# A change to a kernel

A Trainium2 kernel in raw Bass. Each change is traced through the code before it is run; then its result is given, and at the end why.

## The inputs

From the reference program:

~~~python
D_MODEL = 1024
BATCH = 1
SEQ = 256
DEPTH = 2
GRID_W = 64
CTX_LEN = 256
N_MIXERS = 2
N_ATTN_LAYERS = (DEPTH + 1) // 2
N_LRU_LAYERS = DEPTH // 2
HEAD_DIM = 64
N_HEADS = 16
N_KV_HEADS = 4
GROUP = N_HEADS // N_KV_HEADS
WINDOW = 128
ATTN_BLOCK = 128
ROPE_THETA = 10000.0
D_RNN = 1280
LRU_BLOCKS = 16
LRU_BLOCK_W = D_RNN // LRU_BLOCKS
CONV_W = 4
CONV_LEFT = 2
LRU_C = 8.0
N_EXPERTS = 64
TOP_K = 8
N_GROUPS = 8
TOPK_GROUPS = 4
D_EXPERT = 256
ROUTED_SCALE = 2.5
MOE_BLOCK = 128
RMS_EPS = 1e-6
kernel_name = 'hybrid_swa_sink_rglru_moe_dit'
~~~

The reference program's inputs, by name, type and shape:

~~~text
x: float32 [1, 256, 1024]
c: float32 [1, 1024]
ctx: float32 [1, 256, 1024]
c_ctx: float32 [1024]
ada_w: float32 [2, 1024, 6144]
ada_b: float32 [2, 6144]
norm1_g: float32 [2, 1024]
norm2_g: float32 [2, 1024]
attn_w_qkv: float32 [1, 1024, 1536]
attn_w_o: float32 [1, 1024, 1024]
attn_sink: float32 [1, 16]
lru_w_in: float32 [1, 1024, 2560]
lru_conv_w: float32 [1, 4, 1280]
lru_conv_b: float32 [1, 1280]
lru_wa: float32 [1, 2, 16, 80, 80]
lru_ba: float32 [1, 2, 1280]
lru_wx: float32 [1, 2, 16, 80, 80]
lru_bx: float32 [1, 2, 1280]
lru_lam: float32 [1, 2, 1280]
lru_w_out: float32 [1, 1280, 1024]
moe_router_w: float32 [2, 1024, 64]
moe_router_bias: float32 [2, 64]
moe_w_gate: float32 [2, 64, 1024, 256]
moe_w_up: float32 [2, 64, 1024, 256]
moe_w_down: float32 [2, 64, 256, 1024]
shared_w_gate: float32 [2, 1024, 256]
shared_w_up: float32 [2, 1024, 256]
shared_w_down: float32 [2, 256, 1024]
final_g: float32 [1024]
~~~

## The kernel

This version passes the check below. Parts that the changes do not touch are left out, as marked.

~~~python
import math
import concourse.bass as bass
from concourse import mybir
from contextlib import ExitStack
F32 = mybir.dt.float32
BF16 = mybir.dt.bfloat16
F32R = mybir.dt.float32r
I32 = mybir.dt.int32
U32 = mybir.dt.uint32
ALU = mybir.AluOpType
ACT = mybir.ActivationFunctionType
AX = mybir.AxisListType
P = 128
D = 1024
KD = D // P
# ... lines 16 to 18 left out
LAT_TILES = SEQ // P
TILES = TOK // P
# ... lines 21 to 23 left out
GRID_W = 64
# ... lines 25 to 29 left out
QD = HEADS * HD
# ... lines 31 to 41 left out
EXPERTS = 64
TOPK = 8
# ... lines 44 to 46 left out
FE = 256
KF = FE // P
# ... lines 49 to 51 left out
DEST, GAIN = 1, 2
# ... lines 53 to 57 left out
NBMAX = max_blocks(TILES) + 12
# ... lines 59 to 67 left out
class Chain:
    def __init__(self, eng, sem):
        self.eng, self.sem, self.n = eng, sem, 0
# ... lines 71 to 76 left out
class Core:
    def __init__(self, nc, stack, ins, table, out):
        self.nc, self.stack, self.ins, self.out = nc, stack, ins, out
        self.table_dram = table
        self.mod_rows = nc.dram_tensor("mod_rows", (2, 2, NMOD * D), F32, kind="Internal").ap()
        self.h2_rows = nc.dram_tensor("h2_rows", (TOK, D), F32, kind="Internal").ap()
        self.y_rows = nc.dram_tensor("y_rows", (TOK * TOPK, D), F32, kind="Internal").ap()
        self.mod_layer = 0
        self.sems = []
    def sem(self, name):
        self.sems.append(self.nc.alloc_semaphore(name=name))
        return self.sems[-1]
# ... lines 89 to 94 left out
    def mod_slots(self, first, n):
        return self.mods[:, first:first + n, :] if first < 8 else self.mods_rest[:, first - 8:first - 8 + n, :]
    def mod(self, t, m):
        return self.mod_slots(MOD_SLOT[self.mod_layer][t // LAT_TILES][m], 1)[:, 0, :]
    def mod_source(self, layer, stream, a, b):
        rows = self.mod_rows[layer, stream, a * D:b * D]
        return rows.partition_broadcast(P).rearrange("p (m d) -> p m d", d=D)
    def field(self, name, rows=P):
        a, b = FIELD[name]
        return self.table[0:rows, a:b]
# ... lines 105 to 116 stand in the diff
        part = self.groups[n][1]
        return {0: (slice(64, 128), "norm1_g", 2), 2: (slice(0, 64), "norm2_g", 0)}.get(part)
    def smalls(self):
        return sum(4 + (2 if self.scaled(n) else 0) for n in range(len(self.groups)))
    def load_small(self, q):
        ins = self.g.ins
        for n, (layer, part) in enumerate(self.groups):
            for j in range(self.TILES):
                c0 = part * self.W + j * 512
                q.dma_start(self.row[32 * j:32 * j + 32, n, :], ins["ada_b"][layer, c0:c0 + 512].partition_broadcast(32)).then_inc(self.small, 16)
            if self.scaled(n):
                _, name, first = self.scaled(n)
                for j in range(2):
                    rows = slice(32 * (first + j), 32 * (first + j) + 32)
                    q.dma_start(self.gains[rows, :], ins[name][layer, j * 512:j * 512 + 512].partition_broadcast(32)).then_inc(self.small, 16)
    def load(self, q, m):
        n, k = divmod(m, KD)
        layer, part = self.groups[n]
# ... lines 135 to 146 stand in the diff
        last.then_inc(self.used, 1)
    def finish(self, dve, n):
        dve.wait_ge(self.small, 16 * self.smalls())
        dve.wait_ge(self.used, KD * (n + 1))
        dve.tensor_tensor(self.row[:, n, :], self.g.ps[:, self.bank, :], self.row[:, n, :], ALU.add).then_inc(self.added, 1)
        dve.wait_ge(self.added, n + 1)
        if self.scaled(n):
            r = self.scaled(n)[0]
            dve.scalar_tensor_tensor(self.row[r, n, :], self.row[r, n, :], 1.0, self.gains[r, :], ALU.add, ALU.mult).then_inc(self.ready, 1)
        else:
            dve.sem_inc(self.ready, 1)
    def store(self, q, n):
        layer, part = self.groups[n]
        q.wait_ge(self.ready, n + 1)
        for s in range(2):
            for j in range(self.TILES):
                c0 = part * self.W + j * 512
                q.dma_start(self.g.mod_rows[layer, s:s + 1, c0:c0 + 512], self.row[32 * j + s:32 * j + s + 1, n, :]).then_inc(self.stored, 16)
    def wait_stored(self, q, n):
        q.wait_ge(self.stored, 16 * 2 * self.TILES * (n + 1))
def ada_phase(g):
    nc, ins = g.nc, g.ins
    with ExitStack() as st:
# ... lines 170 to 176 stand in the diff
        with nc.Block() as block:
            @block.sync
            def _(sp):
                sp.dma_start(craw[:, 0, :], ins["c"].rearrange("o (p k) -> p (o k)", k=KD)).then_inc(c_ready, 16)
# ... lines 181 to 194 left out
            def _(act):
                act.wait_ge(c_ready, 32)
                act.wait_ge(cs_clear, 1)
                for s in range(2):
                    act.activation(g.cs[:, :, s], craw[:, s, :], ACT.Silu).then_inc(c_silu, 1)
# ... lines 200 to 217 left out
                dve.tensor_copy(g.before_bf[:], g.field("before"))
# ... lines 219 to 224 left out
class NormRows:
    def __init__(self, g, tag, shift, gain):
        self.g, self.shift, self.gain = g, shift, gain
        self.squared, self.rooted = g.sem(tag + "_squared"), g.sem(tag + "_rooted")
        self.steps, self.ready = g.sem(tag + "_steps"), g.sem(tag + "_ready")
    def act(self, act, t):
# ... lines 231 to 233 left out
        act.activation(g.root[:, t:t + 1], g.sumsq[:, t:t + 1], ACT.Sqrt, bias=g.eps[:, 0:1], scale=1.0 / D).then_inc(self.rooted, 1)
    def dve(self, dve, t):
# ... lines 236 to 239 left out
        rows = dve.scalar_tensor_tensor(h, g.x[:, t, :], g.rstd[:, t:t + 1], self.gain(t), ALU.mult, ALU.mult)
        if self.shift is None:
            rows.then_inc(self.ready, 1)
            return
        rows.then_inc(self.steps, 1)
        dve.wait_ge(self.steps, 2 * t + 2)
        dve.tensor_tensor(h, h, self.shift(t), ALU.add).then_inc(self.ready, 1)
def qkv_phase(g, qT, kT, v):
# ... lines 248 to 252 left out
    with ExitStack() as st:
        sb = lambda n, s, d=F32: st.enter_context(nc.sbuf_tensor(n, s, d))
# ... lines 255 to 262 left out
        ada = AdaGroups(g, "ada1", [(0, 1), (0, 2)], 5, [wide(g.mods[:, 0:2, :]), wide(g.mods[:, 2:4, :]), wide(g.h[:, 2:4, :])],
                        g.h[:, 1, :].rearrange("p (n c) -> p n c", c=512), g.h[:, 0, 512:1024])
# ... lines 265 to 283 left out
        with nc.Block() as block:
            @block.sync
            def _(sp):
                src = ins["attn_w_qkv"][0].rearrange("(p k) n -> p k n", k=KD)
                for n, (c, k0, k1) in enumerate(parts):
# ... lines 289 to 291 left out
                    if c < NCH - 2:
                        half, a = divmod(c, 2)
                        for s in range(2):
                            c0 = half * HALF_Q + s * (HALF_Q // 2) + a * (CH // 2)
                            sp.dma_start(w[:, c % 2, k0:k1, s * (CH // 2):(s + 1) * (CH // 2)],
                                         src[:, k0:k1, c0:c0 + CH // 2]).then_inc(done, 16)
# ... lines 298 to 404 left out
            def _(pe):
# ... lines 406 to 435 left out
                for m, (kind, i) in enumerate(chunks):
                    if m >= 2:
                        pe.wait_ge(turned_a if m % 2 else turned_v, m // 2)
                    for t in range(TILES):
                        src = qk[:, t, (QD if kind == "k" else 0) + i * P:(QD if kind == "k" else 0) + (i + 1) * P]
                        last = pe.transpose(g.ps[:, 6 + m % 2, t * P:(t + 1) * P], src, g.ident)
                    last.then_inc(turned, 1)
def attention_phase(g, qT, kT, v, o):
# ... lines 444 to 449 left out
    with ExitStack() as st:
        sb = lambda n, s, d=F32: st.enter_context(nc.sbuf_tensor(n, s, d))
# ... lines 452 to 463 left out
        with nc.Block() as block:
# ... lines 465 to 546 left out
            def _(act):
                def copy(w):
# ... lines 549 to 552 left out
                    act.activation(probT[:, w % 2, k0:TOK], g.ps[:, T_BANK + w % 2, k0:TOK], ACT.Copy).then_inc(evac_a, 1)
# ... lines 554 to 572 left out
def project_phase(g, tag, w_dram, kp, nk, tiles, srcT=None, src=None, spare=None):
    rows = kp if srcT is None else srcT.shape[0]
    nc = g.nc
    with ExitStack() as st:
        sb = lambda n, s, d=F32: st.enter_context(nc.sbuf_tensor(n, s, d))
        w = sb(tag + "_w", [rows, nk, D])
        if srcT is None:
            srcT = sb(tag + "_srcT", [P, KD, tiles * P])
        gated = src[:, 0:2, :] if src is not None else sb(tag + "_gated", [P, 2, D])
        WG = 2
        late_mods = MOD_LOADS1[2:] if g.mod_layer else []
        mod_in = g.sem(tag + "_mod_in")
        w_ready = [g.sem(f"{tag}_w_ready{i}") for i in range(nk // WG)]
        turned, done, h_stored = g.sem(tag + "_turned"), g.sem(tag + "_done"), g.sem(tag + "_h_stored")
        hturned, hT_done = g.sem(tag + "_hturned"), g.sem(tag + "_hT_done")
        g.h_stored, g.h_stores = h_stored, tiles
# ... lines 589 to 595 stand in the diff
            bufs = [qs[:, 4 * m:4 * m + 4, :].rearrange("p m c -> p (m c)") for m in range(2)] + [ks[:].rearrange("p a b c -> p (a b c)")]
            ada = AdaGroups(g, "ada2", [(1, 0)], 2, bufs, vs[:, 0:2, :].rearrange("p a b -> p (a b)")[:, None, :],
                            vs[:, 2:4, :].rearrange("p a b -> p (a b)"))
        with nc.Block() as block:
            def pad(eng, first):
                for i in range(first, nk // WG, 2):
                    eng.memset(w[64:rows, WG * i:WG * (i + 1), :], 0.0).then_inc(padded[first], 1)
            @block.gpsimd
            def _(pool):
                if rows > kp:
# ... lines 606 to 613 left out
            def _(sp):
                for i in range(nk // WG):
                    if rows > kp:
                        sp.wait_ge(padded[i % 2], i // 2 + 1)
                    sp.dma_start(w[0:kp, WG * i:WG * (i + 1), :], w_dram[:, WG * i:WG * (i + 1), :]).then_inc(w_ready[i], 16)
# ... lines 619 to 659 left out
            def _(act):
                for dst, stream, r0, r1 in late_mods:
                    act.dma_start(g.mod_slots(dst, r1 - r0), g.mod_source(g.mod_layer, stream, r0, r1)).then_inc(mod_in, 16)
                if src is not None:
                    for t in range(tiles):
                        act.wait_ge(turned, t + 1)
                        act.activation(srcT[:, 0:KD // 2, t * P:(t + 1) * P],
                                       g.ps[:, 0, :].rearrange("p (k c) -> p k c", c=P), ACT.Copy).then_inc(turned_a, 1)
                def rows_turned(t):
                    act.wait_ge(hturned, t + 1)
                    for b in range(2):
                        act.activation(g.hT[:, 4 * b:4 * b + 4, t * P:(t + 1) * P],
                                       g.ps[:, b, :].rearrange("p (k c) -> p k c", c=P), ACT.Copy).then_inc(hT_done, 1)
# ... lines 673 to 705 left out
class Routes:
    def __init__(self, sb, layer, tiles):
        n = f"l{layer}_"
        self.slot = sb(n + "slot", [P, tiles, EXPERTS])
        self.entry = sb(n + "entry", [P, tiles, EXPERTS, 3 * PIECES], BF16)
        self.expert = sb(n + "expert", [1, NBMAX], I32)
        self.count = sb(n + "count", [1, 1], I32)
class ExpertWeights:
    def __init__(self, g, sb, layer):
        ins, tag = g.ins, f"m{layer}_"
        self.wgu = g.mods[:].rearrange("p m d -> p (m d)").rearrange("p (q a k f) -> p q a k f", q=2, a=2, f=FE)
        self.wd = sb(tag + "wd", [P, 2, KF, D])
        self.wgu_in = [g.sem(f"{tag}wgu_in{q}") for q in range(2)]
        self.wd_in = [g.sem(f"{tag}wd_in{q}") for q in range(2)]
        self.gate_up_w = [ins[n][layer].rearrange("e (p k) f -> e p k f", k=KD) for n in ("moe_w_gate", "moe_w_up")]
        self.down_w = ins["moe_w_down"][layer].rearrange("e (p j) d -> e p j d", j=KF)
# ... lines 722 to 730 left out
class PairWeights:
    def __init__(self, g, sb, layer):
        ins, tag = g.ins, f"m{layer}_"
        self.wgu = sb(tag + "wgu", [P, 2, 2, 2, KD, FE])
        self.wd = sb(tag + "wd", [P, 2, KF, D])
        self.gate_in, self.up_in = ([g.sem(f"{tag}{n}_in{q}") for q in range(2)] for n in ("gate", "up"))
        self.down_in = g.sem(f"{tag}down_in")
        self.gate_w, self.up_w = (ins[n][layer].rearrange("e (p k) f -> e p k f", k=KD) for n in ("moe_w_gate", "moe_w_up"))
        self.down_w = ins["moe_w_down"][layer].rearrange("e (p j) d -> e p j d", j=KF)
# ... lines 740 to 754 left out
def route_phase(g, layer, tiles, routes, weights):
    nc, ins = g.nc, g.ins
    tag = f"r{layer}"
    E, S = EXPERTS, slots_of(tiles)
    full = tiles * P // S
    with ExitStack() as st:
        sb = lambda n, s, d=F32: st.enter_context(nc.sbuf_tensor(f"{tag}_{n}", s, d))
        sem = lambda n: g.sem(f"{tag}_{n}")
# ... lines 763 to 765 left out
        wd = sb("wd", [P, KF, D])
        rbias = sb("rbias", [P, E])
        act_g = g.h[:, 0, :].rearrange("p (t f) -> p t f", f=FE)
        hid = g.h[:, 1, :].rearrange("p (t f) -> p t f", f=FE)
        hidT = sb("hidT", [P, 2, KF, P])
# ... lines 771 to 791 left out
        w_in, wgu_in, wd_in = sem("w_in"), sem("wgu_in"), sem("wd_in")
        routed, scored, gu_done, silued, hid_s = sem("routed"), sem("scored"), sem("gu_done"), sem("silued"), sem("hid_s")
        turned, hidT_s, y_done, gated_s = sem("hid_turned"), sem("hidT_s"), sem("y_done"), sem("gated_s")
        chain_s, masks, pos_done, nblk_s, ends = sem("chain"), sem("masks"), sem("pos_done"), sem("nblk_s"), sem("ends")
        covers_s, owners, blkstart_s, xadd = sem("covers_s"), sem("owners"), sem("blkstart_s"), sem("xadd")
        GU, POS, ROUTER = 2, 6, 7
        Y = (0, 2 if tiles == TILES else 4)
        ENDS, COUNT = (5 if tiles == TILES else 2), TILES * E
        with nc.Block() as block:
# ... lines 801 to 864 left out
            def _(act):
                act.wait_ge(routed, 1)
                act.activation(score[:], g.ps[:, ROUTER, 0:tiles * E].rearrange("p (t e) -> p t e", e=E), ACT.Sigmoid).then_inc(scored, 1)
                for t in range(tiles):
                    act.wait_ge(gu_done, t + 1)
                    act.activation(act_g[:, t, :], g.ps[:, GU + t, 0:FE], ACT.Silu).then_inc(silued, 1)
                for t in range(tiles):
                    act.wait_ge(turned, t + 1)
                    if t >= 2:
                        act.wait_ge(y_done, t - 1)
                    act.activation(hidT[:, t % 2, :, :], g.ps[:, ROUTER, 0:FE].rearrange("p (j c) -> p j c", c=P), ACT.Copy).then_inc(hidT_s, 1)
            @block.vector
            def _(dve):
                chain = Chain(dve, chain_s)
                def hidden(t):
                    dve.wait_ge(silued, t + 1)
                    dve.tensor_tensor(hid[:, t, :], act_g[:, t, :], g.ps[:, GU + t, FE:2 * FE], ALU.mult).then_inc(hid_s, 1)
                def shared_out(t):
                    dve.wait_ge(y_done, t + 1)
# ... lines 884 to 897 left out
                dve.wait_ge(w_in, 32)
# ... lines 899 to 971 left out
def expert_phase(g, layer, tiles, routes, weights):
    nc, ins = g.nc, g.ins
    tag = f"m{layer}"
    S = slots_of(tiles)
    last_token, last_row = tiles * P - 1, tiles * P * TOPK - 1
    with ExitStack() as st:
        sb = lambda n, s, d=F32: st.enter_context(nc.sbuf_tensor(f"{tag}_{n}", s, d))
        sem = lambda n: g.sem(f"{tag}_{n}")
        wgu, wd, wgu_in, wd_in = weights.wgu, weights.wd, weights.wgu_in, weights.wd_in
        xg = [g.h[0:S, q, :] for q in range(2)]
        CHUNKS = 4
        KC = KD // CHUNKS
        TURN_AT, SLOTS_AT, LATE = 1, 2, 3
        w_hi = sb("w_hi", [P, 2, 2, KD, FE], F32R)
        w_lo = sb("w_lo", [P, 2, 2, KD, FE], F32R)
        x_hi = sb("x_hi", [P, 2, KD, S], F32R)
        x_lo = sb("x_lo", [P, 2, KD, S], F32R)
        onehot = sb("onehot", [P, 2, tiles, S], BF16)
# ... lines 990 to 1005 stand in the diff
        def owner(eng, b):
            return eng.value_load(routes.expert[0:1, bass.ds(b, 1)], min_val=0, max_val=EXPERTS - 1)
        def after_wait(eng):
            eng.sem_inc(issue, 1)
        with nc.Block() as block:
            @block.sync
            def _(sp):
                def gate_up(i, q):
                    b = 2 * i + q
                    e = owner(sp, b)
                    sp.wait_ge(lo_s, CHUNKS * b - CHUNKS)
                    after_wait(sp)
                    weights.gate_up(sp, e, q)
                def down(i, q):
                    b = 2 * i + q
                    e = owner(sp, b)
                    sp.wait_ge(y_done, b - 1)
                    after_wait(sp)
                    weights.down(sp, e, q)
                final = last_pair(sp)
# ... lines 1026 to 1032 left out
                down(final, 0)
                down(final, 1)
            @block.gpsimd
            def _(pool):
                def gather(i, q):
                    b = 2 * i + q
                    pool.wait_ge(idx_s, b + 1)
                    if not (isinstance(i, int) and i == 0):
                        pool.wait_ge(xT_turned, b - 1)
                    after_wait(pool)
                    pool.indirect_dma_start(xg[q], None, g.h2_rows[0:tiles * P, :], bass.IndirectOffsetOnAxis(ap=gidx[q][:, 0:1], axis=0),
# ... lines 1044 to 1051 stand in the diff
                                            bounds_check=last_row, oob_is_err=False).then_inc(scattered[q], 16)
                for q in range(2):
                    pool.memset(xg[q], 0.0).then_inc(zeroed, 1)
                pool.wait_ge(zeroed, 2)
                final = last_pair(pool)
# ... lines 1057 to 1062 left out
                with pool.Fori(1, final + 1) as i:
# ... lines 1064 to 1068 left out
                for q in range(2):
                    pool.wait_ge(scattered[q], 16 * final + 16)
                    after_wait(pool)
                    pool.wait_ge(gathered[q], 16 * final + (32 if q else 48))
                    after_wait(pool)
            @block.tensor
            def _(pe):
                def slots(i, q):
# ... lines 1077 to 1081 left out
                    for t in range(tiles):
                        last = pe.matmul(g.ps[0:S, MB + q, 0:3 * PIECES], onehot[:, q, t, :],
                                         routes.entry[:, t, bass.ds(e, 1), :].rearrange("p o c -> p (o c)"),
                                         start=(t == 0), stop=(t == tiles - 1))
                    last.then_inc(meta_done, 1)
                def turn_tokens(i, q, first=False):
                    b = 2 * i + q
                    pe.wait_ge(gathered[q], 16 * (i + 1))
                    if not first:
                        pe.wait_ge(x_split, 2 * b)
                    after_wait(pe)
                    for k in range(KD):
                        last = pe.transpose(g.ps[:, XB + k // 4, (k % 4) * S:(k % 4 + 1) * S], xg[q][:, k::KD], g.ident[0:S, 0:S])
                    last.then_inc(xT_turned, 1)
# ... lines 1096 to 1111 stand in the diff
                    pe.wait_ge(x_split, 2 * b + 2)
                    if not first:
                        pe.wait_ge(hid_s, b)
                    for c in range(CHUNKS):
                        pe.wait_ge(lo_s, CHUNKS * b + (c + 1))
                        after_wait(pe)
                        for k in range(KC * c, KC * (c + 1)):
                            for n, (x, w) in enumerate(((x_hi, w_hi), (x_lo, w_hi), (x_hi, w_lo))):
                                last = pe.matmul(g.ps[0:S, GU, :].rearrange("p (a f) -> p a f", a=2), x[:, q, k, :],
                                                 w[:, q, :, k, :], start=(k == 0 and n == 0), stop=(k == KD - 1 and n == 2))
                        last.then_inc(chunk_used, 1)
                        if c == TURN_AT:
                            turn_tokens(i + q, 1 - q)
                        if c == SLOTS_AT:
                            slots(i + 1 + q, 1 - q)
                    if not first:
                        down(i - 1 + q, 1 - q, 0, first=(isinstance(i, int) and i == 0 and q == 1))
# ... lines 1129 to 1134 stand in the diff
                    last.then_inc(hid_turned, 1)
                    if not first:
# ... lines 1137 to 1144 stand in the diff
                with pe.Fori(1, final + 1) as i:
                    step(i, 0)
                    step(i, 1)
                for j in range(KF):
                    down(final, 1, j)
            @block.scalar
            def _(act):
                def tokens(i, q):
                    b = 2 * i + q
                    act.wait_ge(xT_turned, b + 1)
                    for n in range(2):
                        act.activation(x_hi[:, q, 4 * n:4 * n + 4, :], g.ps[:, XB + n, 0:4 * S].rearrange("p (k c) -> p k c", c=S), ACT.Copy).then_inc(x_high, 1)
                def split_high(i, q, chunks, first=False):
                    b = 2 * i + q
                    if 0 in chunks:
                        act.wait_ge(wgu_in[q], 32 * (i + 1))
                        if not first:
                            act.wait_ge(chunk_used, CHUNKS * b - CHUNKS)
# ... lines 1163 to 1174 stand in the diff
                    if split:
                        split_high(i + q, 1 - q, range(LATE), first=peeled and q == 0)
                    tokens(i + q, 1 - q)
# ... lines 1178 to 1194 stand in the diff
                step(1, 0, wait_y=False)
                step(1, 1)
                with act.Fori(2, final) as i:
                    step(i, 0)
# ... lines 1199 to 1205 stand in the diff
                    b = 2 * i + q
                    e = owner(dve, b)
                    if wait:
                        dve.wait_ge(meta_done, b - 1)
                    dve.scalar_tensor_tensor(onehot[:, q, :, :], routes.slot[:, :, bass.ds(e, 1)].to_broadcast([P, tiles, S]),
                                             g.table[:, bass.ds(b + FIELD[f"negbase{layer}"][0], 1)],
                                             g.field("iota")[:, None, 0:S].to_broadcast([P, tiles, S]),
                                             ALU.add, ALU.is_equal).then_inc(onehot_s, 1)
                def indices(i, q, wait=True):
                    b = 2 * i + q
                    dve.wait_ge(meta_done, b + 1)
                    if wait:
                        dve.wait_ge(gathered[q], 16 * i)
                    pieces = g.ps[0:S, MB + q, 0:3 * PIECES]
                    dve.tensor_reduce(meta[:, bass.ds(b, 1), :].rearrange("p o c -> p (o c)"), pieces.rearrange("p (c m) -> p c m", m=PIECES),
                                      AX.X, ALU.add).then_inc(meta_v, 1)
                    dve.wait_ge(meta_v, b + 1)
                    dve.tensor_scalar(gidx[q][:], meta[:, bass.ds(b, 1), 0], FAR, None, ALU.add).then_inc(idx_s, 1)
                def tokens(i, q):
                    b = 2 * i + q
                    dve.wait_ge(xT_turned, b + 1)
                    for n in range(2):
                        ks = slice(4 * n, 4 * n + 4)
                        dve.wait_ge(x_high, 2 * b + (n + 1))
                        dve.tensor_tensor(x_lo[:, q, ks, :], g.ps[:, XB + n, 0:4 * S].rearrange("p (k c) -> p k c", c=S),
                                          x_hi[:, q, ks, :].bitcast(F32), ALU.subtract).then_inc(x_split, 1)
                def split_low(i, q, chunks):
                    b = 2 * i + q
                    for c in chunks:
# ... lines 1235 to 1247 stand in the diff
                        split_low(i + q, 1 - q, range(LATE))
                    tokens(i + q, 1 - q)
                    indices(i + 1 + q, 1 - q)
                    first = isinstance(i, int) and i == 0 and q == 0
                    dve.wait_ge(silued, b + 1)
# ... lines 1253 to 1274 stand in the diff
                step(1, 0, first_y=True)
                step(1, 1)
                with dve.Fori(2, final) as i:
                    step(i, 0)
# ... lines 1279 to 1285 stand in the diff
    S = slots_of(tiles)
    last_token, last_row = tiles * P - 1, tiles * P * TOPK - 1
    half = (slice(0, S), slice(S, 2 * S))
    with ExitStack() as st:
        sb = lambda n, s, d=F32: st.enter_context(nc.sbuf_tensor(f"{tag}_{n}", s, d))
        sem = lambda n: g.sem(f"{tag}_{n}")
        wgu, wd = weights.wgu, weights.wd
        xg, ysb = g.h[:, 0, :], g.h[:, 2, :]
        xT = sb("xT", [P, KD, P])
        onehot = sb("onehot", [P, tiles, P], BF16)
        meta = sb("meta", [P, NBMAX // 2, 3])
        gidx = sb("gidx", [P, 1], U32)
        sidx = sb("sidx", [P, 1], U32)
        act_g = sb("act_g", [P, FE])
        hid = sb("hid", [P, FE])
        hidT = sb("hidT", [P, KF, P])
        gathered, scattered, zeroed, issue = sem("gathered"), sem("scattered"), sem("zeroed"), sem("issue")
        onehot_s, meta_done, meta_v, idx_s = sem("onehot_s"), sem("meta_done"), sem("meta_v"), sem("idx_s")
        xT_turned, xT_a, xT_v = sem("xT_turned"), sem("xT_a"), sem("xT_v")
        gate_done, up_done, silued, hid_s = sem("gate_done"), sem("up_done"), sem("silued"), sem("hid_s")
        hid_turned, hidT_s, y_done = sem("hid_turned"), sem("hidT_s"), sem("y_done")
        y_a, y_v, sidx_s = sem("y_a"), sem("y_v"), sem("sidx_s")
        GU, YB, XB, HB, MB = 0, 1, 3, 5, 6
# ... lines 1309 to 1316 left out
        with nc.Block() as block:
            @block.sync
            def _(sp):
                def gate_up(before, q):
# ... lines 1321 to 1323 left out
                    sp.sem_inc(issue, 1)
# ... lines 1325 to 1327 left out
                    sp.sem_inc(issue, 1)
                    for s in range(2):
                        weights.up(sp, experts[s], q, s)
                def down(i):
                    experts = [owner(sp, 2 * i + s) for s in range(2)]
                    sp.wait_ge(y_done, i)
                    sp.sem_inc(issue, 1)
# ... lines 1335 to 1346 left out
            def _(pool):
                def gather(i):
# ... lines 1349 to 1351 left out
                    pool.sem_inc(issue, 1)
                    pool.indirect_dma_start(xg, None, g.h2_rows[0:tiles * P, :], bass.IndirectOffsetOnAxis(ap=gidx[:, 0:1], axis=0),
                                            bounds_check=last_token, oob_is_err=False).then_inc(gathered, 16)
                def scatter(i):
                    pool.wait_ge(y_a, i + 1)
                    pool.wait_ge(y_v, i + 1)
                    pool.wait_ge(sidx_s, i + 1)
                    pool.sem_inc(issue, 1)
                    pool.indirect_dma_start(g.y_rows[0:tiles * P * TOPK, :], bass.IndirectOffsetOnAxis(ap=sidx[:, 0:1], axis=0), ysb, None,
                                            bounds_check=last_row, oob_is_err=False).then_inc(scattered, 16)
                pool.memset(xg, 0.0).then_inc(zeroed, 1)
                pool.wait_ge(zeroed, 1)
# ... lines 1364 to 1374 left out
                pool.sem_inc(issue, 1)
                pool.wait_ge(gathered, 32 * turns + 48)
                pool.sem_inc(issue, 1)
            @block.tensor
            def _(pe):
# ... lines 1380 to 1390 left out
                def turn_tokens(i):
                    pe.wait_ge(gathered, 16 * i + 16)
                    if not peeled(i):
                        pe.wait_ge(xT_a, i)
                        pe.wait_ge(xT_v, i)
                    pe.sem_inc(issue, 1)
                    for k in range(KD):
                        last = pe.transpose(g.ps[:, XB + k // 4, (k % 4) * P:(k % 4 + 1) * P], xg[:, k::KD], g.ident)
                    last.then_inc(xT_turned, 1)
                def project(q, r, a, loaded, done):
                    pe.wait_ge(loaded[q], 32 * r + 32)
                    pe.sem_inc(issue, 1)
# ... lines 1403 to 1442 left out
            def _(act):
                def tokens(i):
                    act.wait_ge(xT_turned, i + 1)
                    act.activation(xT[:, 0:4, :], g.ps[:, XB, :].rearrange("p (k c) -> p k c", c=P), ACT.Copy).then_inc(xT_a, 1)
# ... lines 1447 to 1465 left out
            def _(dve):
# ... lines 1467 to 1476 left out
                def indices(i):
                    dve.wait_ge(meta_done, i + 1)
                    if not peeled(i):
                        dve.wait_ge(gathered, 16 * i)
                    for s in range(2):
                        pieces = g.ps[half[s], MB, 9 * s:9 * s + 9]
                        dve.tensor_reduce(meta[half[s], bass.ds(i, 1), :].rearrange("p o c -> p (o c)"),
                                          pieces.rearrange("p (c m) -> p c m", m=PIECES), AX.X, ALU.add).then_inc(meta_v, 1)
                    dve.wait_ge(meta_v, 2 * i + 2)
                    last = dve.tensor_scalar(gidx[:], meta[:, bass.ds(i, 1), 0], FAR, None, ALU.add)
                    last.then_inc(idx_s, 1)
                def tokens(i):
                    dve.wait_ge(xT_turned, i + 1)
                    dve.tensor_copy(xT[:, 4:8, :], g.ps[:, XB + 1, :].rearrange("p (k c) -> p k c", c=P)).then_inc(xT_v, 1)
# ... lines 1491 to 1515 left out
def combine_phase(g, layer, tiles):
# ... lines 1517 to 1519 left out
    KH = TOPK // 2
    jobs = [(t, part) for t in range(tiles) for part in range(2)]
    with ExitStack() as st:
        sb = lambda n, s, d=F32: st.enter_context(nc.sbuf_tensor(f"{tag}_{n}", s, d))
        rows = sb("rows", [P, 4, KH, D])
# ... lines 1525 to 1528 left out
        src = g.y_rows[0:tiles * P * TOPK, :].rearrange("(t p k) d -> t p k d", p=P, k=TOPK)
# ... lines 1530 to 1592 left out
def lru_in_phase(g, par, uc, gate, hsum):
    nc, ins = g.nc, g.ins
    CH = 320
    CB_BLOCKS = CH // RW
# ... lines 1597 to 1599 left out
    with ExitStack() as st:
        sb = lambda n, s, d=F32: st.enter_context(nc.sbuf_tensor(n, s, d))
# ... lines 1602 to 1615 left out
        done, evac, turned, padded = g.sem("li_done"), g.sem("li_evac"), g.sem("li_turned"), g.sem("li_padded")
# ... lines 1617 to 1622 left out
        for n, (i, t) in enumerate(jobs):
            if 1 <= i <= U:
                per_job = CB_BLOCKS // (TILES if i < U else LAT_TILES)
                first = CB_BLOCKS * (i - 1) + per_job * t
# ... lines 1627 to 1630 left out
        with nc.Block() as block:
            @block.sync
            def _(sp):
                src = ins["lru_w_in"][0].rearrange("(p k) n -> p k n", k=KD)
# ... lines 1635 to 1763 left out
def lru_scan_phase(g, par, uc, gate, hsum):
# ... lines 1765 to 1768 left out
    groups = [range(sum(sizes[:i]), sum(sizes[:i + 1])) for i in range(len(sizes))]
    SLOTS = 2 * max(sizes)
    GB = 3
    with ExitStack() as st:
        sb = lambda n, s, d=F32: st.enter_context(nc.sbuf_tensor("ls_" + n, s, d))
        sem = lambda n: g.sem("ls_" + n)
# ... lines 1775 to 1786 left out
        w_in, wa_padded = [sem("w_in0"), sem("w_in1")], sem("wa_padded")
        w_done, zs, ln_s, chain_s = sem("w_done"), sem("zs"), sem("ln_s"), sem("chain")
        rates, halved, sig, bus, exps, sqs, omts, roots, scans = (sem(n) for n in ("rates", "halved", "sig", "bus", "exps", "sqs", "omts", "roots", "scans"))
        gturned, gated, acts, padded = sem("gturned"), sem("gated"), sem("acts"), sem("padded")
        lam = par[:, LAM * RB:(LAM + 2) * RB]
        arow, again = sb("ada_row", [P, 2, 512]), sb("ada_gains", [P, 512])
        bufs = [part.rearrange("p m d -> p (m d)") for part in (g.mods[:, 4:6, :], g.mods[:, 6:8, :], g.x[:, LAT_TILES:TILES, :])]
        ada = AdaGroups(g, "ada3", [(1, 1), (1, 2)], 7, bufs, arow, again)
# ... lines 1795 to 1938 left out
def backbone(nc, ins, table, out):
    with ExitStack() as stack:
        g = Core(nc, stack, ins, table, out)
        sb = lambda n, s, d=F32: stack.enter_context(nc.sbuf_tensor(n, s, d))
# ... lines 1943 to 1948 left out
        g.ps = stack.enter_context(nc.psum_tensor("ps", [P, 8, 512], F32))
# ... lines 1950 to 1955 left out
        with ExitStack() as layer:
            g.mods_rest = layer.enter_context(nc.sbuf_tensor("mods_rest", [P, 4, D], F32))
# ... lines 1958 to 2002 left out
def shape_table():
# ... lines 2004 to 2031 left out
    row = (tok // GRID_W).astype(f)[:, None] * inv
# ... lines 2033 to 2039 left out
def kernel(**inputs):
# ... lines 2041 to 2046 left out
    for name in _INS:
        a = _np.ascontiguousarray(inputs[name])
        arrays[f"in_{name}"] = a
        ins[name] = nc.dram_tensor(f"in_{name}", a.shape, _mybir.dt.from_np(a.dtype), kind="ExternalInput").ap()
    arrays["in_table"] = shape_table()
    table = nc.dram_tensor("in_table", arrays["in_table"].shape, F32, kind="ExternalInput").ap()
# ... lines 2053 to 2056 left out
~~~

## The check

Each version is built for the chip and then run in the instruction-level simulator with its race detector on. The run must end, and the outputs must be finite and agree with the reference within bounds. A version can fail by a data race, a semaphore race, a deadlock, NaN or inf, wrong values, a read of memory that it has not written, or a refusal by the build. The simulator fills memory that was never written with NaN and refuses most reads of bytes that still belong to an earlier tile. The race detector takes semaphore waits and drains, with what follows from them, as order. Queue order serves between TensorE's matmuls and transposes, except in the row-tile case below; on another engine it does not order a compute instruction's write after an earlier compute instruction's read, whatever the distance. It also counts as data races, when nothing orders them, two engines on one PSUM bank and 32-partition quadrant, reads included; two matmuls from different row tiles of one tiling mode into one bank and quadrant; and two Pool instructions in which different Q7 cores both read or both write the same 16 partitions, the cores being counted from each operand's start partition. A wait on an engine's compute instruction covers its earlier compute instructions. Most reads of SBUF or PSUM bytes last written under another tensor's name are refused, padding included.

## Change 1, to the kernel above

~~~diff
--- before.py
+++ after.py
@@ -105,12 +105,12 @@
 class AdaGroups:
     W = 2 * D
     TILES = 4
-    def __init__(self, g, tag, groups, bank, w, row, gains):
-        self.g, self.groups, self.bank, self.bufs = g, groups, bank, len(w)
+    def __init__(self, g, tag, groups, bank, w, row, gains, share=1):
+        self.g, self.groups, self.bank, self.bufs, self.share = g, groups, bank, len(w), share
         self.count = len(groups) * KD
         self.w, self.row, self.gains = w, row, gains
         bufs = self.bufs
-        self.w_in = [g.sem(f"{tag}_w_in{i}") for i in range(bufs)]
+        self.w_in = [g.sem(f"{tag}_w_in{i}") for i in range(bufs // share)]
         self.small, self.used, self.added = g.sem(tag + "_small"), g.sem(tag + "_used"), g.sem(tag + "_added")
         self.ready, self.stored = g.sem(tag + "_ready"), g.sem(tag + "_stored")
     def scaled(self, n):
@@ -135,12 +135,12 @@
         if m >= self.bufs:
             q.wait_ge(self.used, m - self.bufs + 1)
         src = self.g.ins["ada_w"][layer].rearrange("(p k) n -> p k n", k=KD)[:, k, part * self.W:(part + 1) * self.W]
-        q.dma_start(self.w[m % self.bufs], src).then_inc(self.w_in[m % self.bufs], 16)
+        q.dma_start(self.w[m % self.bufs], src).then_inc(self.w_in[m % self.bufs // self.share], 16)
     def project(self, pe, m):
         n, k = divmod(m, KD)
         if k == 0 and n:
             pe.wait_ge(self.added, n)
-        pe.wait_ge(self.w_in[m % self.bufs], 16 * (m // self.bufs + 1))
+        pe.wait_ge(self.w_in[m % self.bufs // self.share], 16 * self.share * (m // self.bufs + 1))
         for j in range(self.TILES):
             last = pe.matmul(self.g.ps[32 * j:32 * j + 32, self.bank, :], self.g.cs[:, k, :], self.w[m % self.bufs][:, j * 512:(j + 1) * 512],
                              start=(k == 0), stop=(k == KD - 1))
@@ -170,7 +170,7 @@
         sb = lambda n, s, d=F32: st.enter_context(nc.sbuf_tensor(n, s, d))
         craw = sb("ada_craw", [P, 2, KD])
         wbuf, arow, again = sb("ada0_w", [P, KD, 2 * D]), sb("ada0_row", [P, 1, 512]), sb("ada0_gains", [P, 512])
-        ada = AdaGroups(g, "ada0", [(0, 0)], 0, [wbuf[:, m, :] for m in range(KD)], arow, again)
+        ada = AdaGroups(g, "ada0", [(0, 0)], 0, [wbuf[:, m, :] for m in range(KD)], arow, again, share=2)
         c_ready, c_silu, cs_clear = g.sem("ada_c_ready"), g.sem("ada_c_silu"), g.sem("ada_cs_clear")
         mod_in, x_in, consts = g.sem("mod_in0"), g.sem("x_in"), g.sem("consts")
         norm = NormRows(g, "n1", lambda t: g.mod(t, SH1), lambda t: g.mod(t, SC1))
@@ -589,7 +589,7 @@
         norm = NormRows(g, tag + "_n2", lambda t: g.mod(t, SH2), lambda t: g.mod(t, SC2))
         turned_a, turned_v = g.sem(tag + "_turned_act"), g.sem(tag + "_turned_dve")
         gated_s, added = g.sem(tag + "_gated_s"), g.sem(tag + "_added")
-        padded = [g.sem(f"{tag}_padded{i}") for i in range(2)]
+        padded = [g.sem(f"{tag}_padded{i}") for i in range(2)] if rows > kp else []
         ada = None
         if spare:
             qs, ks, vs = spare
@@ -990,16 +990,18 @@
         meta = sb("meta", [S, NBMAX, 3])
         gidx = [sb(f"gidx{q}", [S, 1], U32) for q in range(2)]
         sidx = [sb(f"sidx{q}", [S, 1], U32) for q in range(2)]
-        act_g = sb("act_g", [S, FE])
-        hid = sb("hid", [S, FE])
-        hidT = sb("hidT", [P, 2, KF, S])
+        act_g, hid = g.mods_rest[0:S, 0, 0:FE], g.mods_rest[0:S, 0, FE:2 * FE]
+        hidT = g.mods_rest[:, 0, 2 * FE:2 * FE + 2 * S].rearrange("p (q c) -> p q c", q=2)
+        hidT_hi, hidT_lo = sb("hidT_hi", [P, 2, S], F32R), sb("hidT_lo", [P, 2, S], F32R)
+        wd_hi, wd_lo = sb("wd_hi", [P, D], F32R), sb("wd_lo", [P, D], F32R)
         ysb = [g.h[0:S, 2 + q, :] for q in range(2)]
         pair = lambda n: [sem(n + "0"), sem(n + "1")]
         gathered, scattered = pair("gathered"), pair("scattered")
         onehot_s, meta_done, idx_s, xT_turned, x_high, x_split = (sem(n) for n in ("onehot_s", "meta_done", "idx_s", "xT_turned", "x_high", "x_split"))
         silued, hid_s, hid_turned, hidT_s = (sem(n) for n in ("silued", "hid_s", "hid_turned", "hidT_s"))
-        y_done, y_a, y_v, sidx_s, zeroed, issue, meta_v = (sem(n) for n in ("y_done", "y_a", "y_v", "sidx_s", "zeroed", "issue", "meta_v"))
+        y_done, y_copied, sidx_s, zeroed, issue, meta_v = (sem(n) for n in ("y_done", "y_copied", "sidx_s", "zeroed", "issue", "meta_v"))
         hi_s, lo_s, chunk_used = (sem(n) for n in ("hi_s", "lo_s", "chunk_used"))
+        hidT_high, hidT_split, wd_hi_s, wd_lo_s, first_down = (sem(n) for n in ("hidT_high", "hidT_split", "wd_hi_s", "wd_lo_s", "first_down"))
         GU, YB, XB, HB, MB = 0, 1, 3, 5, 6
         def last_pair(eng):
             return (eng.value_load(routes.count[0:1, 0:1], min_val=EXPERTS - 3, max_val=max_blocks(tiles) - 3) >> 1) + 1
@@ -1044,8 +1046,7 @@
                                             bounds_check=last_token, oob_is_err=False).then_inc(gathered[q], 16)
                 def scatter(i, q):
                     b = 2 * i + q
-                    pool.wait_ge(y_a, b + 1)
-                    pool.wait_ge(y_v, b + 1)
+                    pool.wait_ge(y_copied, b + 1)
                     pool.wait_ge(sidx_s, b + 1)
                     after_wait(pool)
                     pool.indirect_dma_start(g.y_rows[0:tiles * P * TOPK, :], bass.IndirectOffsetOnAxis(ap=sidx[q][:, 0:1], axis=0), ysb[q], None,
@@ -1096,16 +1097,19 @@
                 def down(i, q, j, first=False):
                     b = 2 * i + q
                     if j == 0:
-                        pe.wait_ge(hidT_s, b + 1)
-                        pe.wait_ge(wd_in[q], 16 * (i + 1))
+                        pe.wait_ge(hidT_split, b + 1)
+                        pe.wait_ge(wd_lo_s, b + 1)
                         if not first:
-                            pe.wait_ge(y_a, b)
-                            pe.wait_ge(y_v, b)
+                            pe.wait_ge(y_copied, b)
+                        for m, (h, w) in enumerate(((hidT_hi, wd_hi), (hidT_hi, wd_lo), (hidT_lo, wd_hi))):
+                            for n in range(2):
+                                last = pe.matmul(g.ps[0:S, YB + n, :], h[:, q, :], w[:, n * 512:(n + 1) * 512], start=(m == 0), stop=False)
+                        last.then_inc(first_down, 1)
+                        return
+                    pe.wait_ge(hidT_s, b + 1)
                     for n in range(2):
-                        last = pe.matmul(g.ps[0:S, YB + n, :], hidT[:, q, j, :], wd[:, q, j, n * 512:(n + 1) * 512],
-                                         start=(j == 0), stop=(j == KF - 1))
-                    if j == KF - 1:
-                        last.then_inc(y_done, 1)
+                        last = pe.matmul(g.ps[0:S, YB + n, :], hidT[:, q, :], wd[:, q, j, n * 512:(n + 1) * 512], start=False, stop=True)
+                    last.then_inc(y_done, 1)
                 def step(i, q):
                     b = 2 * i + q
                     first = isinstance(i, int) and i == 0 and q == 0
@@ -1129,6 +1133,7 @@
                     pe.wait_ge(hid_s, b + 1)
                     if not first:
                         pe.wait_ge(hidT_s, b)
+                        pe.wait_ge(hidT_split, b)
                     after_wait(pe)
                     for j in range(KF):
                         last = pe.transpose(g.ps[:, HB, j * S:(j + 1) * S], hid[:, j::KF], g.ident[0:S, 0:S])
@@ -1137,8 +1142,8 @@
                         down(i - 1 + q, 1 - q, 1)
                 slots(0, 0)
                 slots(0, 1)
+                turn_tokens(0, 0, first=True)
                 slots(1, 0)
-                turn_tokens(0, 0, first=True)
                 final = last_pair(pe)
                 step(0, 0)
                 step(0, 1)
@@ -1163,12 +1168,18 @@
                     for c in chunks:
                         k = slice(KC * c, KC * (c + 1))
                         act.activation(w_hi[:, q, :, k, :], wgu[:, q, :, k, :], ACT.Copy).then_inc(hi_s, 1)
-                def y_half(i, q, wait=True):
+                def down_high(i, q):
+                    b = 2 * i + q
+                    act.wait_ge(wd_in[q], 16 * (i + 1))
+                    if not (isinstance(i, int) and i == 0 and q == 0):
+                        act.wait_ge(first_down, b)
+                    act.activation(wd_hi[:], wd[:, q, 0, :], ACT.Copy).then_inc(wd_hi_s, 1)
+                def copy_y(i, q, wait=True):
                     b = 2 * i + q
                     act.wait_ge(y_done, b + 1)
                     if wait:
                         act.wait_ge(scattered[q], 16 * i)
-                    act.activation(ysb[q][:, 0:512], g.ps[0:S, YB, :], ACT.Copy).then_inc(y_a, 1)
+                    act.activation(ysb[q], g.ps[0:S, YB:YB + 2, :].rearrange("p a b -> p (a b)"), ACT.Copy).then_inc(y_copied, 1)
                 def step(i, q, wait_y=True, split=True):
                     b = 2 * i + q
                     peeled = isinstance(i, int) and i == 0
@@ -1178,17 +1189,20 @@
                     act.wait_ge(chunk_used, CHUNKS * (b + 1))
                     if not (peeled and q == 0):
                         act.wait_ge(hid_s, b)
-                    act.activation(act_g[:], g.ps[0:S, GU, 0:FE], ACT.Silu).then_inc(silued, 1)
+                    act.activation(act_g, g.ps[0:S, GU, 0:FE], ACT.Silu).then_inc(silued, 1)
                     if split:
                         split_high(i + q, 1 - q, range(LATE, CHUNKS))
                     act.wait_ge(hid_turned, b + 1)
                     if not peeled:
                         act.wait_ge(y_done, b - 1)
-                    act.activation(hidT[:, q, :, :], g.ps[:, HB, 0:KF * S].rearrange("p (j c) -> p j c", c=S), ACT.Copy).then_inc(hidT_s, 1)
+                    act.activation(hidT_hi[:, q, :], g.ps[:, HB, 0:S], ACT.Copy).then_inc(hidT_high, 1)
+                    act.activation(hidT[:, q, :], g.ps[:, HB, S:2 * S], ACT.Copy).then_inc(hidT_s, 1)
+                    down_high(i, q)
                     if not (peeled and q == 0):
-                        y_half(i - 1 + q, 1 - q, wait=wait_y)
-                split_high(0, 0, range(CHUNKS), first=True)
+                        copy_y(i - 1 + q, 1 - q, wait=wait_y)
+                split_high(0, 0, range(LATE), first=True)
                 tokens(0, 0)
+                split_high(0, 0, range(LATE, CHUNKS), first=True)
                 final = last_pair(act)
                 step(0, 0)
                 step(0, 1, wait_y=False)
@@ -1199,7 +1213,7 @@
                     step(i, 1)
                 step(final, 0)
                 step(final, 1, split=False)
-                y_half(final, 1)
+                copy_y(final, 1)
             @block.vector
             def _(dve):
                 def pick(i, q, wait=True):
@@ -1235,13 +1249,17 @@
                         k = slice(KC * c, KC * (c + 1))
                         dve.wait_ge(hi_s, CHUNKS * b + (c + 1))
                         dve.tensor_tensor(w_lo[:, q, :, k, :], wgu[:, q, :, k, :], w_hi[:, q, :, k, :].bitcast(F32), ALU.subtract).then_inc(lo_s, 1)
-                def y_half(i, q, wait=True):
+                def row_index(i, q, wait=True):
                     b = 2 * i + q
                     if wait:
                         dve.wait_ge(scattered[q], 16 * i)
                     dve.tensor_scalar(sidx[q][:], meta[:, bass.ds(b, 1), DEST], FAR, None, ALU.add).then_inc(sidx_s, 1)
-                    dve.wait_ge(y_done, b + 1)
-                    dve.tensor_copy(ysb[q][:, 512:D], g.ps[0:S, YB + 1, :]).then_inc(y_v, 1)
+                def down_low(i, q):
+                    b = 2 * i + q
+                    dve.wait_ge(hidT_high, b + 1)
+                    dve.tensor_tensor(hidT_lo[:, q, :], g.ps[:, HB, 0:S], hidT_hi[:, q, :].bitcast(F32), ALU.subtract).then_inc(hidT_split, 1)
+                    dve.wait_ge(wd_hi_s, b + 1)
+                    dve.tensor_tensor(wd_lo[:], wd[:, q, 0, :], wd_hi[:].bitcast(F32), ALU.subtract).then_inc(wd_lo_s, 1)
                 def step(i, q, first_y=False, split=True):
                     b = 2 * i + q
                     if split:
@@ -1253,22 +1271,24 @@
                     dve.wait_ge(meta_v, b + 1)
                     if not first:
                         dve.wait_ge(hid_turned, b)
-                    dve.scalar_tensor_tensor(hid[:], act_g[:], meta[:, bass.ds(b, 1), GAIN], g.ps[0:S, GU, FE:2 * FE],
+                    dve.scalar_tensor_tensor(hid, act_g, meta[:, bass.ds(b, 1), GAIN], g.ps[0:S, GU, FE:2 * FE],
                                              ALU.mult, ALU.mult).then_inc(hid_s, 1)
                     if split:
                         split_low(i + q, 1 - q, range(LATE, CHUNKS))
                     if not first:
-                        y_half(i - 1 + q, 1 - q, wait=not first_y)
+                        row_index(i - 1 + q, 1 - q, wait=not first_y)
                     pick(i + 2, q)
+                    down_low(i, q)
                 pick(0, 0, wait=False)
+                indices(0, 0, wait=False)
                 pick(0, 1, wait=False)
-                indices(0, 0, wait=False)
                 indices(0, 1, wait=False)
+                split_low(0, 0, range(LATE))
+                tokens(0, 0)
+                split_low(0, 0, range(LATE, CHUNKS))
                 pick(1, 0)
                 indices(1, 0)
                 pick(1, 1)
-                split_low(0, 0, range(CHUNKS))
-                tokens(0, 0)
                 final = last_pair(dve)
                 step(0, 0)
                 step(0, 1, first_y=True)
@@ -1279,7 +1299,7 @@
                     step(i, 1)
                 step(final, 0)
                 step(final, 1, split=False)
-                y_half(final, 1)
+                row_index(final, 1)
 def expert_pair_phase(g, layer, tiles, routes, weights):
     nc = g.nc
     tag = f"m{layer}"
~~~

### Trace

1. The hunks in order.
- `AdaGroups`: new `share`; `w_in` has `bufs // share` semaphores, the wait becomes `16 * share * (m // bufs + 1)`.
- `ada0` gets `share=2`.
- `padded` is allocated only when `rows > kp`.
- `expert_phase` buffers: `act_g`, `hid`, `hidT` move into `g.mods_rest[:, 0, ...]`; new F32R tiles `hidT_hi`, `hidT_lo`, `wd_hi`, `wd_lo`; `y_a`, `y_v` become `y_copied`; five new semaphores.
- Pool `scatter` waits on `y_copied`.
- PE `down`: j = 0 is six F32R matmuls into banks YB, YB+1; j = 1 stays fp32.
- PE `step`: adds `wait_ge(hidT_split, b)` before the transposes into bank HB = 5; `turn_tokens(0, 0)` moves before `slots(1, 0)`.
- ACT: `down_high`, `copy_y` over both Y banks, two copies out of bank HB, prologue reordered.
- DVE: `row_index`, `down_low` (reads bank HB), prologue reordered.

2. Shared `w_in` in `ada0`. `bufs = KD = 8`, `count = 8`, four semaphores. Loads m = 0 and 1 both add 16 to `w_in[0]`; `project` for m = 0 and m = 1 waits `16 * 2 * 1 = 32`. For m = 6, 7 it is `w_in[3]` at 32. Can a partial count meet the wait? Each semaphore receives exactly two DMAs, so 32 is the full total and needs both. `m >= self.bufs` never holds, so no load waits on `used` and no cycle arises. The other groups keep `share=1` and the old arithmetic.

3. `padded = []`. The printed uses are in `pad` and under `if rows > kp` on Pool and SP. Any other caller of `pad` lies in lines left out.

4. `mods_rest` as scratch. Offsets per partition: `act_g` 0:256, `hid` 256:512, `hidT` 512:512+2S; with S at most 128 this ends at 768 of 1024. The three are disjoint. ACT's Silu writes `act_g` before DVE reads it (`silued >= b + 1`), DVE writes `hid` before the transposes (`hid_s >= b + 1`), ACT writes `hidT[:, q, :]` before PE's `hidT_s >= b + 1`. All are written under the name `mods_rest`. Whether slot 8 of the modulation rows is read again after this phase, and whether `mods_rest` is live here, is in lines left out.

5. Bank HB, the writer. PE step b: `pe.transpose(g.ps[:, HB, j * S:(j + 1) * S], ...)` for j = 0, 1, then `hid_turned` reaches b + 1. Before it PE waits `hidT_s >= b` and `hidT_split >= b`, which cover ACT's second copy and DVE's subtract of block b − 1; ACT's first copy precedes the second on the same engine and is covered by that wait. Write after read is closed.

6. Bank HB, the readers. After `act.wait_ge(hid_turned, b + 1)` ACT issues:
- A1: `act.activation(hidT_hi[:, q, :], g.ps[:, HB, 0:S], ACT.Copy).then_inc(hidT_high, 1)`
- A2: `act.activation(hidT[:, q, :], g.ps[:, HB, S:2 * S], ACT.Copy).then_inc(hidT_s, 1)`

DVE in `down_low`:
- `dve.wait_ge(hidT_high, b + 1)`
- V1: `dve.tensor_tensor(hidT_lo[:, q, :], g.ps[:, HB, 0:S], ...)`

A2 and V1 both read bank 5 on all 128 partitions, so all four quadrants. Is V1 ordered against A2? The wait on `hidT_high` covers A1 and ACT's earlier instructions, not A2, which follows it.

7. Other waits that might order V1 after A2, for b = 0. DVE before V1 in `step(0, 0)`: `split_low(0, 1, range(3))` waits `hi_s` 5..7; `tokens(0, 1)` waits `xT_turned >= 2` and `x_high` 3, 4; `indices(1, 1)` waits `meta_done >= 4`, `gathered[1] >= 16` and `meta_v >= 4`; `silued >= 1` and `meta_v >= 1`; `split_low(0, 1, range(3, 4))` waits `hi_s >= 8`; `pick(2, 0)` waits `meta_done >= 3`. On ACT, `hi_s` = 8 comes from `split_high(0, 1, range(LATE, CHUNKS))`, which stands before A1. `meta_done` = 4 comes from PE's `slots(1, 1)` inside step 0, before the transposes. None of these follows A2. The wait on `wd_hi_s >= b + 1` does follow A2, since `down_high` comes after it, but it stands after V1.

8. The other direction: is A2 ordered after V1? Between A1 and A2 there is no wait at all, and ACT waits on `hidT_split` nowhere. So for b = 0 the pair A2, V1 is unordered, and likewise for b = 1, a middle block and the last: `row_index` waits `scattered[q] >= 16 * i`, which stems from `copy_y` of an older block, and `hid_turned >= b` is older too. The Trainium skill, page "PSUM — Partial Sum Buffer", states that ScalarE and VectorE reading one bank and quadrant at once collide even on disjoint columns. The check counts this as a data race. Compare `tokens`: DVE waits `x_high >= 2 * b + n + 1` and reads bank XB + n while ACT moves on to bank XB + n + 1, a different bank. Here the second ACT read stays in bank 5.

9. Does the run reach that point? Prologue for deadlock. DVE: `pick(0, 0)`, `indices(0, 0)` needs `meta_done >= 1` from `slots(0, 0)`; `pick(0, 1)`, `indices(0, 1)` needs `slots(0, 1)`. PE then runs `turn_tokens(0, 0)`, needing `gathered[0] >= 16`, which needs `idx_s >= 1`, already given. ACT: `split_high` chunks 0..2, `tokens(0, 0)` on `xT_turned >= 1`, chunk 3. DVE: `split_low` 0..2, `tokens(0, 0)`, chunk 3, `pick(1, 0)`, which frees `slots(1, 0)` and `meta_done` = 3 for `indices(1, 0)`. The increments of `hi_s` and `lo_s` keep chunk order 1..4. No cycle appears in the printed lines.

10. `wd_hi`, `wd_lo`, single buffers. `down_high` for b waits `first_down >= b`, the six matmuls of block b − 1, which waited `wd_lo_s >= b`; so both earlier readers of `wd_hi` are done. V2 writes `wd_lo` after `wd_hi_s >= b + 1`, which follows that same wait. PE issues `down(b − 1, 0)` in step b before `hid_turned` = b + 1, so `first_down >= b` is met in time. The removed `pe.wait_ge(wd_in[q], ...)` is replaced by the chain `wd_in` → `wd_hi_s` → `wd_lo_s`, one DMA count for both j. SP reloads `wd[:, q]` after `y_done >= b - 1`, which follows `wd_lo_s`.

11. Accumulation and Y banks. `start=(m == 0)` marks the first matmul in each of banks 1 and 2; the j = 1 matmuls add with `start=False`; no other group uses those banks between. PE waits `y_copied >= b` before overwriting; `copy_y` is now the sole reader. `hidT_lo[:, q]` is rewritten after `hidT_high`, behind ACT's `y_done >= b - 1`.

12. Space. New tiles: 8192 bytes for `wd_hi`, `wd_lo` plus 16·S bytes; removed: 2048 plus 16·S bytes. Net growth is 6 KiB per partition. The total cannot be formed from the printed lines.

13. Weighing. The unordered pair A2 and V1 on bank 5 exists for every block from b = 0 and does not depend on the schedule, as no semaphore links them. Possible faults in unseen lines (space, reuse of `mods_rest` slot 0) are not shown by the printed code; wrong values would show only at the end. The forecast is a data race, a PSUM bank conflict between ScalarE and VectorE in the first step of `expert_phase`.

Verdict before the run: it fails with a data race (chance of passing: 6 in 100).

### Result

The version failed with a data race.

~~~text
PsumBankConflict: PSUM bank conflict (core 0): DVE READ(ps) and the earlier Activation READ(ps) both use PSUM bank 5, partitions 0-31, and nothing orders them: the earlier instruction is Activation instruction #195 and engine DVE is only synchronized with Activation instructions through #194.
Prior Instruction I-4550 : ACT Activation out=[dt.float32@mods_rest_set+512:[[4096, 128], [1, 128]]] in=[dt.float32@ps_set+2688:[[4096, 128], [1, 128]], 0, 1, 0] func=ActivationFunctionType.Copy  update:S[m0_hidT_s]++1
Current Instruction I-4922 : DVE TensorTensor wait:S[m0_hidT_high]>=1 out=[dt.float32r@m0_hidT_lo_set:[[256, 128], [1, 128]]] in=[dt.float32@ps_set+2560:[[4096, 128], [1, 128]], dt.float32@m0_hidT_hi_set:[[256, 128], [1, 128]]] op=AluOpType.subtract  update:S[m0_hidT_split]++1
~~~

## Trying a fix

Steps 6 to 8 found this fault. Activation #195, I-4550, is A2; I-4922 is V1, synchronized only through #194, A1. Both read bank 5. The repair can put A2 before V1: waiting on `hidT_s` does so and covers A1 as well.

~~~diff
--- before.py
+++ after.py
@@ -1257,5 +1257,5 @@
                 def down_low(i, q):
                     b = 2 * i + q
-                    dve.wait_ge(hidT_high, b + 1)
+                    dve.wait_ge(hidT_s, b + 1)
                     dve.tensor_tensor(hidT_lo[:, q, :], g.ps[:, HB, 0:S], hidT_hi[:, q, :].bitcast(F32), ALU.subtract).then_inc(hidT_split, 1)
                     dve.wait_ge(wd_hi_s, b + 1)
~~~

Both ACT reads of bank 5 now finish before the DVE subtract, and the next transposes already wait on `hidT_s` and `hidT_split`. No cycle is added, since ACT waits for nothing between its two copies; counts and space stay the same, and `hidT_high` is merely left without a waiter. The remaining risk is a hidden fault, chiefly the reuse of `mods_rest` slot 0 against left-out lines. The printed buffer chains hold, so a pass is likely. Chance of passing: 84 in 100.

The patched version passed the check.

The pass confirms that waiting on `hidT_s` orders both ScalarE reads before the VectorE read and opens no deadlock; the patched version was not run on a chip. The patch cures the fault with no order beyond the needed one. It gives up only the forbidden overlap, and leaves `hidT_high` incremented without a waiter. A ScalarE wait on `hidT_split` before the second copy would be another place to mend.

## Why change 1 failed

The check counts two engines on one bank and quadrant as a race when nothing orders them, reads included. The Trainium skill, page "PSUM — Partial Sum Buffer", gives the same rule from trn2 measurements: colliding reads raise `PSUM_COLLISION` and mostly return wrong data. A chip is harmed whenever the two reads overlap in time (not run). The kernel before the change had one reader of `HB`, a single ScalarE copy.

The trace in hindsight. The forecast of the trace was right, and steps 6 to 8, which decided it, hold.

Step 3 counts a Pool use of `padded` among the printed ones; only the condition `if rows > kp` is printed there. Steps 3, 4 and 12 rested on left-out lines, and so did step 9, since the waits of `slots` and the calls of the Pool prologue are not printed. The patched version passed, which settles for this check the doubts on `padded`, on reusing `mods_rest` as scratch, on the 6 KiB growth and on a prologue deadlock.

To carry over. When a change lets a second engine read or write a PSUM bank and 32-partition quadrant, list every access of the first engine to them and check that the second engine's wait covers the last of them, or that the later ones wait in turn. Disjoint columns in the same bank and quadrant give no protection.
